# A change to a kernel

A Trainium2 kernel in raw Bass. Each change is traced through the code before it is run; then its result is given, and at the end why.

## The inputs

From the reference program:

~~~python
D_MODEL = 1024
BATCH = 1
SEQ = 512
DEPTH = 1
DEC_BATCH = 8
DEC_SEQ = 4
PAST_LEN = 4096
PAGE_SIZE = 128
MIX_DIM = D_MODEL
CONV_DIM = MIX_DIM // 2
CONV_HEADS = 8
CONV_WIDTH = 3
SSM_DIM = MIX_DIM - CONV_DIM
SSM_GROUP = 16
SSM_GROUPS = SSM_DIM // SSM_GROUP
SSM_STATE = 64
IN_DIM = 3 * CONV_DIM + SSM_DIM
N_EXPERT_GROUPS = 4
EXPERTS_PER_GROUP = 8
N_EXPERTS = N_EXPERT_GROUPS * EXPERTS_PER_GROUP
TOP_K = 2
D_EXPERT = D_MODEL // 4
N_MOD = 6
EPS = 1e-6
DT_MIN = 1e-3
DT_MAX = 1e-1
kernel_name = 'hymba_conv_s5_hmoe_adaln_step'
~~~

The reference program's inputs, by name, type and shape:

~~~text
x_prompt: float32 [1, 512, 1024]
x_sample: float32 [8, 4, 1024]
state_conv: float32 [1, 8, 2, 512]
state_ssm_re: float32 [1, 8, 32, 64]
state_ssm_im: float32 [1, 8, 32, 64]
c_prompt: float32 [1, 1024]
c_sample: float32 [8, 1024]
w_ada: float32 [1, 1024, 6144]
b_ada: float32 [1, 6144]
norm1_g: float32 [1, 1024]
norm2_g: float32 [1, 1024]
w_in: float32 [1, 1024, 2048]
conv_w: float32 [1, 3, 512]
lambda_re: float32 [1, 32, 64]
lambda_im: float32 [1, 32, 64]
log_dt: float32 [1, 32]
ssm_b_re: float32 [1, 32, 64, 16]
ssm_b_im: float32 [1, 32, 64, 16]
ssm_c_re: float32 [1, 32, 16, 64]
ssm_c_im: float32 [1, 32, 16, 64]
ssm_d: float32 [1, 512]
w_glu: float32 [1, 512, 512]
b_glu: float32 [1, 512]
out_norm_conv_g: float32 [1, 512]
out_norm_ssm_g: float32 [1, 512]
w_out: float32 [1, 1024, 1024]
w_router_group: float32 [1, 1024, 4]
b_router_group: float32 [1, 4]
w_router_expert: float32 [1, 4, 1024, 8]
b_router_expert: float32 [1, 4, 8]
w_expert_gate: float32 [1, 32, 1024, 256]
w_expert_up: float32 [1, 32, 1024, 256]
w_expert_down: float32 [1, 32, 256, 1024]
final_norm_g: float32 [1024]
~~~

## The kernel

This version passes the check below. Parts that the changes do not touch are left out, as marked.

~~~python
from contextlib import ExitStack
import math
import concourse.bass as bass
from concourse import mybir
F32 = mybir.dt.float32
BF16 = mybir.dt.bfloat16
I32 = mybir.dt.int32
ALU = mybir.AluOpType
ACT = mybir.ActivationFunctionType
AX_X = mybir.AxisListType.X
P = 128
D = 1024
KT = D // P
NP_TOK, NB, NS = 512, 8, 4
NS_TOK = NB * NS
TOK = NP_TOK + NS_TOK
# ... lines 17 to 21 left out
FT = 4
CH = 8
NC = NP_TOK // CH
YC = NB + NC
UC = YC + NB
GR, GH, ST = 32, 16, 64
# ... lines 28 to 42 left out
STREAM = [("ada", 0, None, "b0", None), ("ada", 1, None, "b1", None), ("ada", 2, None, "h0", None), ("ada", 3, None, "late", None),
          ("in", 0, None, "T", None), ("ada", 4, 0, "h0", ("ada", 2)), ("ada", 4, 1, "h1", ("ada", 2)),
          ("in", 1, None, "b0", ("ada", 0)), ("in", 2, None, "b1", ("ada", 1)), ("ada", 5, 0, "h2", ("S", (1, 3))),
          ("ada", 5, 1, "h0", ("ada", 4)), ("ada", 6, 0, "h1", ("ada", 4)), ("ada", 6, 1, "h2", ("ada", 5)),
          ("ada", 7, 0, "h0", ("ada", 5)), ("ada", 7, 1, "h1", ("ada", 6)), ("ada", 8, 0, "h2", ("ada", 6)),
          ("in", 3, None, "b0", ("zc", (3, 1))), ("ada", 8, 1, "h0", ("ada", 7)), ("ada", 9, 0, "h1", ("ada", 7)),
          ("ada", 9, 1, "h2", ("ada", 8)), ("ada", 10, 0, "h0", ("ada", 8)), ("ada", 10, 1, "h1", ("ada", 9)),
          ("ada", 11, 0, "h2", ("ada", 9)), ("ada", 11, 1, "h0", ("ada", 10)), ("out", 0, None, "b1", ("zv", (3, 1))),
          ("glu", 0, None, "h0", ("ada", 11)), ("out", 1, None, "b0", ("zb", (3, 1)))]
BUFS = ("b0", "b1", "h0", "h1", "h2", "T", "late")
BLOCK_OF = {o[:3]: (o[3], sum(r[3] == o[3] for r in STREAM[:n + 1])) for n, o in enumerate(STREAM)}
ORDER = [4, 0, 1, 2, 3]
OUT_SEQ = ["ms00", "ms01", "mc11", "hT4", "mc20", "rl4", "ms10", "ms11", "mc21", "hT0", "mc30", "rl0", "ms20", "hT1",
           "ms21", "rl1", "mc31", "ms30", "ms31", "hT2", "rl2", "hT3", "rl3"]
def bank_jobs():
    jobs = [("ada", 0, "v")]
    for i in range(4):
        jobs += [("xT", (i, 0), "a"), ("xT", (i, 1), "v")]
    jobs += [("xTs", 0, "v")]
    jobs += [("ada", c, "v") for c in range(1, 4)] + [("modT", 0, "v")]
    jobs += [("zu", (f, h), "a") for f in range(FT) for h in range(2)]
    jobs += [("WT", (r, q), "a") for r in range(2) for q in range(4)]
    jobs += [("U1", (f, h), "a") for f in range(FT) for h in range(2)]
    jobs += [("G", (e, q), "a") for q in range(4) for e in range(2)]
    jobs += [("U2", q, "av"[q % 2]) for q in range(8)]
    jobs += [("S", (r, q), "v") for q in range(4) for r in range(2)]
    for f in range(FT):
        jobs += [("zc", (f, h), "a") for h in range(2)] + [("ada", 4 + f, "a")]
    for f in range(FT):
# ... lines 72 to 78 stand in the diff
    for step in OUT_SEQ:
        kind, i = step[:2], int(step[2])
        if kind == "hT":
            jobs += [("hT", (i, 0), "a"), ("hT", (i, 1), "a")]
        elif kind == "rl":
            jobs += [("rl", i, "v")]
        else:
            jobs += [(kind, (i, int(step[3])), "a" if kind == "mc" else "v")]
    jobs += [("pos", 0, "v")]
    return jobs
JOBS = bank_jobs()
JOB_OF = {(name, key): n for n, (name, key, _) in enumerate(JOBS)}
def emptied(n):
    owner = JOBS[n][2]
    return owner, sum(o == owner for _, _, o in JOBS[:n + 1])
def build(nc, t):
    ctx = ExitStack()
    with ctx:
        def sem(name):
            return ctx.enter_context(nc.semaphore(name))
        arena_start = -(-nc.sbuf_base // 32) * 32
        arena = ctx.enter_context(nc.sbuf_tensor("arena", [P, KB(207.5)], F32))
        banks = [ctx.enter_context(nc.psum_tensor(f"bank{b}", [P, 512], F32)) for b in range(8)]
        def at(k, *shape, rows=P, dt=F32):
            n = 1
            for s in shape:
                n *= s
            words = n if dt != BF16 else (n + 1) // 2
            v = arena[0:rows, KB(k):KB(k) + words]
            if dt != F32:
                v = v.bitcast(dt)
            if len(shape) == 1:
                return v
            names = "abcd"[:len(shape)]
            return v.rearrange(f"p ({' '.join(names)}) -> p {' '.join(names)}",
                               **{names[i]: shape[i] for i in range(1, len(shape))})
        def bc3(v, shape):
            for _ in range(len(shape) - v.ndim):
                v = v.unsqueeze(v.ndim)
            return v.to_broadcast(shape)
        block_buf = {"b0": at(0, KT, 512), "b1": at(16, KT, 512), "h0": at(32, KT, 512), "h1": at(40, FT, 512),
# ... lines 120 to 126 stand in the diff
        rot_a, rot_b = at(48, NJ, NC), at(52, NJ, NC)
        rot_w = [at(56, NJ, NC), at(60, NJ, NC)]
        mod_late = at(133, 8, QC)
# ... lines 130 to 141 stand in the diff
        h2T = [at(105, KT, P), at(109, KT, P)]
        hT = at(116, KT, TOK)
        gates = at(116, 4, D)
        WT = [at(133, NJ, P), at(141, NJ, P)]
        gates_s = at(133, 4, D, rows=NS_TOK)
        CA = [at(149, NJ, CH + 1, GH), at(158, NJ, CH + 1, GH)]
        u_ph = at(167, FT, CH, UC)
        x1 = at(149, 5, D)
        fg = at(169, D)
        par = at(177, 2560)
        u_pk = at(177, GR, UC)
        sg = at(177, FT, TOK)
        mod_first = at(187, 4, QC)
        E = [at(187, NJ, NC), at(191, NJ, NC)]
        yT = at(187, FT, TOK)
        h2 = [at(187, D), at(191, D)]
# ... lines 158 to 164 stand in the diff
        sqc = at(105, FT, TOK)
        ident = at(205, P)
        small = at(205.5, 512)
        fvec = small[:, 0:FT * 7].rearrange("p (f v) -> p f v", v=7)
        one = small[:, 28:29]
# ... lines 170 to 175 left out
        ms = small[:, 384:389]
# ... lines 177 to 194 left out
        bc = par_at(4, NJ * GH)
        b_in = [bc[:, r, :].rearrange("p (j h) -> p j h", h=GH) for r in range(2)]
        c_in = [bc[:, 2 + r, :].rearrange("p (j h) -> p j h", h=GH) for r in range(2)]
# ... lines 198 to 231 left out
        xg = [at(105, D), at(109, D)]
        xT = [at(181, KT, ROWS2), at(185, KT, ROWS2)]
        yo = [at(189, D), at(193, D)]
# ... lines 235 to 237 left out
        y01 = [at(8 * i, 2, D) for i in range(5)]
        acc = [at(40 + 4 * i, D) for i in range(5)]
        x2 = [at(60 + 4 * i, D) for i in range(5)]
        junk = at(80, D)
        x1_back = [at(k, D) for k in (116, 120, 124, 133, 137)]
# ... lines 243 to 245 left out
        par_in, conv_in, wr_in, x_again = (sem(n) for n in ("par_in", "conv_in", "wr_in", "x_again"))
# ... lines 247 to 249 left out
        bank_free = {"a": sem("bank_free_act"), "v": sem("bank_free_dve")}
        dchain, achain, pchain = sem("dve_chain"), sem("act_chain"), sem("pool_chain")
        consts, small_set = sem("consts"), sem("small_set")
        silu_e, sil_ready = sem("silu_exp"), sem("sil_ready")
        ss_x, rstd_ready, xn_ready = sem("ss_x"), sem("rstd_ready"), sem("xn_ready")
# ... lines 255 to 267 stand in the diff
        msm_ready, mrstd_ready = sem("msm_ready"), sem("mrstd_ready")
        m4_scaled = sem("m4_scaled")
        x1_ready = sem("x1_ready")
        ss_x1, rstd1_ready, h2_ready = sem("ss_x1"), sem("rstd1_ready"), sem("h2_ready")
        h2_stored = [sem("h2_stored0"), sem("h2_stored1")]
        lg_ready, ex_ready, d_ready, dex_ready = sem("lg_ready"), sem("ex_ready"), sem("d_ready"), sem("dex_ready")
        moe_consts, mask_ready, route_ready = sem("moe_consts"), sem("mask_ready"), sem("route_ready")
        in_full = [[sem(f"in_full{s}_{h}") for h in range(2)] for s in range(NSLOT)]
# ... lines 276 to 292 left out
        mod_d = nc.dram_tensor("mod_rows", [ROWS, 4, D], F32, kind="Internal").ap()
        x1_d = nc.dram_tensor("x1_rows", [TOK, D], F32, kind="Internal").ap()
        h2_d = nc.dram_tensor("h2_rows", [TOK, D], F32, kind="Internal").ap()
        y_d = nc.dram_tensor("expert_rows", [2 * TOK, D], F32, kind="Internal").ap()
        def job(name, key=0):
            return JOB_OF[(name, key)]
        def bank(n):
            return banks[n % 8]
        def wait_full(eng, n):
            eng.wait_ge(bank_full, n + 1)
        def wait_emptied(eng, n):
            owner, count = emptied(n)
            eng.wait_ge(bank_free[owner], count)
# ... lines 306 to 314 left out
        def _(sp):
            sp.dma_start(cT, t["cT"]).then_inc(c_loaded, 16)
            for dst, src in ((lam, t["lam"]), (bc, t["bc"])):
                sp.dma_start(dst, src).then_inc(par_in, 16)
            sp.dma_start(fvec, t["fvec"]).then_inc(row_in, 16)
            for i, (t0, rows) in enumerate(TILES):
                src = t["x_prompt"][t0:t0 + rows, :] if i < 4 else t["x_sample"]
                sp.dma_start(x_tok[0:rows, i, :], src).then_inc(x_in[i], 16)
            def quarters(dst, row, blocks, done):
                src = row.rearrange("r (c j n) -> r c j n", c=blocks, j=4)
                for j in range(4):
                    sp.dma_start(dst[32 * j:32 * (j + 1), :, :], src[0:1, :, j, :].partition_broadcast(32)).then_inc(done, 16)
            for kind, c, part, b, after in STREAM:
                if after is not None:
                    wait_full(sp, job(*after))
# ... lines 330 to 333 left out
                sp.dma_start(block_buf[b][:, 0:kts, :], src.rearrange("p (k n) -> p k n", k=kts)).then_inc(block_in[b], 16)
# ... lines 335 to 340 left out
            def load(k):
                s = k % NSLOT
                for h in range(2):
                    sp.dma_start(slot[s][h], t["w_exp"][k][:, 2048 * h:2048 * h + 2048].rearrange("p (k n) -> p k n", k=4)
                                 ).then_inc(in_full[s][h], 16)
            def load_down(k):
                s = k % NSLOT
                for h in range(2):
                    a = KT * 512 + D * h
                    sp.dma_start(slot[s][2 + h], t["w_exp"][k][:, a:a + D]).then_inc(down_full[s], 16)
            def load_rest(p):
                for k in range(NSLOT, NE):
                    sp.wait_ge(gu_done, count(p, (k - NSLOT) // 2 + 1))
                    load(k)
                sp.wait_ge(down_done, count(p, PAIRS - 1))
                sp.dma_start(at(116, 2, D), x1_d[0:2 * P, :].rearrange("(i p) d -> p i d", i=2)).then_inc(x1_landed, 16)
                for i, (t0, n) in enumerate(TILES):
                    if i >= 2:
                        sp.dma_start(x1_back[i][0:n, :], x1_d[t0:t0 + n, :]).then_inc(x1_landed, 16)
            wait_full(sp, job("YT", (3, 1)))
            sp.wait_ge(states_ready, 1)
# ... lines 362 to 371 stand in the diff
            sp.wait_ge(x1_stored, 16 * 5)
            load(5)
            load_down(5)
            load_rest(0)
            sp.wait_ge(route_ready, 1)
            passes = sp.value_load(npass[0:1, 0:1], min_val=1, max_val=RANKS)
            with sp.If(passes > 1):
                with sp.Fori(1, passes) as p:
                    sp.wait_ge(pass_open, p + 1)
                    load(0)
                    load_down(0)
                    sp.wait_ge(x1_landed, p * 64)
                    for k in range(1, NSLOT):
                        load(k)
                        load_down(k)
                    load_rest(p)
            def store_y(i):
                t0, n = TILES[i]
                sp.wait_ge(y_ready, i + 1)
                dst = t["y_prompt"][t0:t0 + n, :] if i < 4 else t["y_sample"]
                sp.dma_start(dst, x2[i][0:n, :]).then_inc(y_out, 16)
            sp.dma_start(gates[:, 3, :], mod_d[0:1, 3, :].partition_broadcast(P)).then_inc(gt2_in, 16)
            sp.wait_ge(x1_landed, passes * 64)
            for b in range(NB):
                sp.dma_start(gates_s[NS * b:NS * (b + 1), 3, :],
                             mod_d[1 + b:2 + b, 3, :].partition_broadcast(NS)).then_inc(gt2_in, 16)
            sp.wait_ge(pass_open, passes + 1)
            for i, (t0, n) in enumerate(TILES):
                sp.dma_start(y01[i][0:n], y_d[2 * t0:2 * (t0 + n), :].rearrange("(t k) d -> t k d", k=2)).then_inc(y_in[i], 16)
            for i in range(5):
                store_y(i)
            sp.wait_ge(y_out, 16 * 5)
        @block.gpsimd
        def _(pool):
            def link(ins):
                link.n += 1
                ins.then_inc(pchain, 1)
                pool.wait_ge(pchain, link.n)
            link.n = 0
            def power(out, sums, tmp_, width, done):
                link(pool.tensor_scalar(tmp_, sums, 1.0 / width, EPS, ALU.mult, ALU.add))
                pool.tensor_tensor(out, tmp_, half[0:out.shape[0], 0:out.shape[1]], ALU.pow).then_inc(done, 1)
            link(pool.memset(ident, 0.0))
            pool.affine_select(out=ident, in_=ident, compare_op=ALU.not_equal, fill=1.0, base=0,
                               pattern=[[-1, P]], channel_multiplier=1).then_inc(consts, 1)
            pool.memset(one, 1.0).then_inc(consts, 1)
            pool.memset(small[:, 384:414], 1.0).then_inc(small_set, 1)
            link(pool.memset(half, -0.5))
# ... lines 420 to 433 stand in the diff
            pool.wait_ge(scan_done, 1)
            pool.dma_start(t["o_ssm_p"], small[:, 432:464]).then_inc(state_out, 16)
            pool.wait_ge(cv_ready, 1)
            pool.dma_start(t["o_conv_p"], cv_p[:, :, NP_TOK:NP_TOK + 2]).then_inc(state_out, 16)
            pool.dma_start(t["o_conv_s"], cv_s[:, :, :, NS:NS + 2]).then_inc(state_out, 16)
# ... lines 439 to 445 left out
            flat = gates[:, 0:3, :].rearrange("p v n -> p (v n)")
            flat_s = gates_s[:, 0:3, :].rearrange("p v n -> p (v n)")
            pool.dma_start(flat, rows[0:1, :].partition_broadcast(P)).then_inc(gates_in, 16)
            for b in range(NB):
                pool.dma_start(flat_s[NS * b:NS * (b + 1), :],
# ... lines 451 to 457 stand in the diff
            pool.dma_start(fg, t["final_g"]).then_inc(x_again, 16)
            pool.dma_start(wr, t["w_router"]).then_inc(wr_in, 16)
            pool.dma_start(br, t["b_router"]).then_inc(wr_in, 16)
            wait_full(pool, job("ss", 0))
            link(pool.memset(tri, 1.0))
# ... lines 463 to 470 left out
            pool.sem_inc(moe_consts, 1)
            pool.wait_ge(msm_ready, 1)
            pool.tensor_tensor(rstd_m, ms_m, half, ALU.pow).then_inc(mrstd_ready, 1)
            for p, i in enumerate(ORDER):
                t0, n = TILES[i]
                pool.wait_ge(ss_x1, p + 1)
                power(rstd[0:n, i:i + 1], ms[0:n, i:i + 1], ms[0:n, i:i + 1], D, rstd1_ready)
                pool.wait_ge(h2_ready, p + 1)
                pool.dma_start(h2_d[t0:t0 + n, :], h2[p % 2][0:n, :]).then_inc(h2_stored[p % 2], 16)
                pool.dma_start(x1_d[t0:t0 + n, :], x1[0:n, i, :]).then_inc(x1_stored, 16)
            wait_full(pool, job("rl", ORDER[-1]))
            for b in range(2):
                link(pool.memset(xg[b], 0.0))
            pool.wait_ge(h2_stored[0], 16 * 3)
            pool.wait_ge(h2_stored[1], 16 * 2)
            pool.wait_ge(route_ready, 1)
            passes = pool.value_load(npass[0:1, 0:1], min_val=1, max_val=RANKS)
            def gather(p, c):
# ... lines 489 to 491 left out
                pool.sem_inc(rows_go, 1)
                pool.indirect_dma_start(
                    out=xg[c % 2], out_offset=None, in_=h2_d[:, :],
                    in_offset=bass.IndirectOffsetOnAxis(ap=idx[:, c, 1:2], axis=0),
                    bounds_check=TOK - 1, oob_is_err=False).then_inc(gathered[c % 2], 16)
            def scatter(p, c):
                pool.wait_ge(ya_ready, count(p, c + 1))
                pool.wait_ge(yv_ready, count(p, c + 1))
                pool.sem_inc(rows_go, 1)
                pool.indirect_dma_start(
                    out=y_d[:, :], in_=yo[c % 2], in_offset=None,
                    out_offset=bass.IndirectOffsetOnAxis(ap=idx[:, c, 0:1], axis=0),
                    bounds_check=2 * TOK - 1, oob_is_err=False).then_inc(scattered[c % 2], 16)
# ... lines 505 to 516 left out
        def _(act):
            def link(ins):
                link.n += 1
                ins.then_inc(achain, 1)
                act.wait_ge(achain, link.n)
            link.n = 0
            def done(ins):
                ins.then_inc(bank_free["a"], 1)
# ... lines 525 to 527 left out
            for i, (t0, n) in enumerate(TILES):
# ... lines 529 to 531 left out
                nc.scalar.activation(junk_x[0:n, :], x_tok[0:n, i, :], ACT.Square,
                                     accum_out=ms[0:n, i:i + 1]).then_inc(ss_x, 1)
# ... lines 534 to 570 left out
            for f in range(FT):
                for h in range(2):
                    n = job("U1", (f, h))
                    wait_full(act, n)
                    done(nc.scalar.activation(u_cm[:, 8 * f:8 * f + 8, 4 * h:4 * h + 4, :],
                                              bank(n)[0:UC, :].rearrange("p (l g h) -> p g l h", l=4, g=8), ACT.Copy))
            wait_emptied(act, job("xTs"))
            for q in range(4):
                for e in range(2):
                    n = job("G", (e, q))
                    wait_full(act, n)
                    done(nc.scalar.activation(g_sb[:, 8 * q + e:8 * q + 8:2, :],
                                              bank(n)[0:GH, :].rearrange("p (j n) -> p j n", j=4), ACT.Copy))
            for q in range(0, 8, 2):
                n = job("U2", q)
                wait_full(act, n)
                done(nc.scalar.activation(u_pk[:, 4 * q:4 * q + 4, :],
                                          bank(n)[:, 0:4 * UC].rearrange("p (g c) -> p g c", g=4), ACT.Copy))
            def ada_late(c):
                n = job("ada", c)
                wait_full(act, n)
                done(nc.scalar.activation(mod_late[:, c - 4, :], bank(n)[:, 0:QC], ACT.Copy))
            act.wait_ge(T_built, 16 * CH)
            for f in range(FT):
                for h in range(2):
                    n = job("zc", (f, h))
                    wait_full(act, n)
                    done(nc.scalar.activation(y_conv[:, f, HTOK * h:HTOK * (h + 1)], bank(n)[:, 0:HTOK], ACT.Copy))
# ... lines 599 to 601 left out
            act.wait_ge(conv_done, 1)
            act.wait_ge(state_out, 16 * 3)
            nc.scalar.activation(sqc, y_conv, ACT.Square).then_inc(sqc_ready, 1)
            for q in range(4):
                for e in range(2):
                    n = job("Y", (q, e))
# ... lines 608 to 616 stand in the diff
                    wait_full(act, n)
                    done(nc.scalar.activation(sg[:, m, HTOK * h:HTOK * (h + 1)], bank(n)[:, 0:HTOK],
                                              ACT.Sigmoid, bias=fvec[:, m, 1:2]))
            act.wait_ge(ysm_ready, 1)
            nc.scalar.activation(sq, sg, ACT.Square).then_inc(sq_ready, 1)
            act.wait_ge(mrstd_ready, 1)
            def conv_half(i, h):
                rows = TILES[i][1]
                n, q = job("mc", (i, h)), 2 * (i + 1) + h
                wait_full(act, n)
                if q >= 4:
                    act.wait_ge(x1_ready, q - 3)
                done(nc.scalar.activation(mix_t[q % 4][0:rows, :], bank(n)[0:rows, :], ACT.Copy,
                                          scale=rstd_m[0:rows, i:i + 1]))
            def turned(i):
                p, rows = ORDER.index(i), TILES[i][1]
                if p >= 2:
                    wait_full(act, job("rl", ORDER[p - 2]))
                for h in range(2):
                    n = job("hT", (i, h))
                    wait_full(act, n)
                    done(nc.scalar.activation(h2T[p % 2][:, 4 * h:4 * h + 4, 0:rows],
                                              bank(n)[:, :].rearrange("p (k n) -> p k n", k=4)[:, :, 0:rows], ACT.Copy))
            def square(i):
                p, rows = ORDER.index(i), TILES[i][1]
# ... lines 642 to 648 stand in the diff
                nc.scalar.activation(mix_t[h][0:NS_TOK, :], bank(job("m4"))[NS_TOK * h:NS_TOK * (h + 1), :], ACT.Copy,
                                     scale=rstd_m[0:NS_TOK, 4:5]).then_inc(m4_scaled, 1)
            conv_half(0, 0)
            conv_half(0, 1)
            conv_half(1, 0)
# ... lines 654 to 676 left out
            def x_half(p, c):
# ... lines 678 to 680 left out
                copy(xT[c % 2][:, 0:4, :].rearrange("p k n -> p (k n)"), banks[0][:, :]).then_inc(xa_ready, 1)
            def silu(p, c):
# ... lines 683 to 685 left out
                nc.scalar.activation(gate_s[c % 2], banks[2 + c % 2][:, 0:DE], ACT.Silu).then_inc(gs_ready, 1)
            def y_half(p, c):
# ... lines 688 to 690 left out
                copy(yo[c % 2][:, 0:512], banks[6][:, :]).then_inc(ya_ready, 1)
            def load_next_down(c):
                for k in (2 * c + NSLOT, 2 * c + 1 + NSLOT):
                    if k < NE:
                        s = k % NSLOT
                        for h in range(2):
                            a = KT * 512 + D * h
                            act.dma_start(slot[s][2 + h], t["w_exp"][k][:, a:a + D]).then_inc(down_full[s], 16)
# ... lines 699 to 707 left out
            for i, (t0, n) in enumerate(TILES):
# ... lines 709 to 711 left out
                nc.scalar.activation(junk[0:n, :], x1_back[i][0:n, :], ACT.Square, accum_out=ms[0:n, i:i + 1]).then_inc(ss_x2, 1)
        @block.vector
        def _(dve):
            V = nc.vector
            def link(ins):
                link.n += 1
                ins.then_inc(dchain, 1)
                dve.wait_ge(dchain, link.n)
            link.n = 0
            def done(ins):
                done.n += 1
                ins.then_inc(bank_free["v"], 1)
                dve.wait_ge(bank_free["v"], done.n)
            done.n = 0
            def tt(out, a, b, op):
                link(V.tensor_tensor(out, a, b, op))
# ... lines 728 to 771 left out
            def ada_rows(c):
# ... lines 773 to 777 left out
                dve.sem_inc(mod_row_ready, 1)
# ... lines 779 to 804 left out
            for k in range(1, KT, 2):
                V.tensor_scalar(hT[:, k, 0:NP_TOK], hT[:, k, 0:NP_TOK], modT[:, KT + k, 0:1], modT[:, k, 0:1],
                                ALU.mult, ALU.add).then_inc(h_dve, 1)
            n = job("xTs")
            wait_full(dve, n)
            hs = hT[:, :, NP_TOK:TOK].rearrange("p k (b s) -> p k b s", s=NS)
            ps = bank(n)[:, 0:KT * NS_TOK].rearrange("p (k b s) -> p k b s", k=KT, b=NB)
            done(V.tensor_tensor(hs, ps, modT[:, KT:2 * KT, 1:ROWS].unsqueeze(3).to_broadcast([P, KT, NB, NS]), ALU.mult))
            tt(hs, hs, modT[:, 0:KT, 1:ROWS].unsqueeze(3).to_broadcast([P, KT, NB, NS]), ALU.add)
            dve.sem_inc(hs_ready, 1)
            tt(den, lr, lr, ALU.mult)
            tt(x_, li, li, ALU.mult)
            tt(den, den, x_, ALU.add)
# ... lines 818 to 820 left out
            tt(fr, fr, den, ALU.mult)
            tt(fi, fi, den, ALU.mult)
            cmul(bb, [bc3(fr, [P, NJ, GH]), bc3(fi, [P, NJ, GH])], b_in, tmp_at(NJ, GH))
            cmul([w for w in w_p],
                 [bc3(pw[r][:, :, CH - 1::-1], [P, NJ, CH, GH]) for r in range(2)],
                 [bb[r].unsqueeze(2).to_broadcast([P, NJ, CH, GH]) for r in range(2)], tmp_at(NJ, CH, GH))
            dve.sem_inc(w_ready, 1)
            cmul(CA, [bc3(pw[r], [P, NJ, CH + 1, GH]) for r in range(2)],
                 [c_in[r].unsqueeze(2).to_broadcast([P, NJ, CH + 1, GH]) for r in range(2)], tmp_at(NJ, CH + 1, GH), neg_im=True)
            dve.sem_inc(ca_ready, 1)
            for q in range(1, 8, 2):
                n = job("U2", q)
                wait_full(dve, n)
                done(V.tensor_copy(u_pk[:, 4 * q:4 * q + 4, :], bank(n)[:, 0:4 * UC].rearrange("p (g c) -> p g c", g=4)))
            for q in range(4):
                for r in range(2):
# ... lines 837 to 842 stand in the diff
                cur = o
            link(V.memset(E[0][:, :, 0:1], 1.0))
            link(V.memset(E[1][:, :, 0:1], 0.0))
            have = 1
            while have < NC:
# ... lines 848 to 854 left out
            tt(r8, mag, mag, ALU.mult)
            tt(r8, r8, r8, ALU.mult)
            tt(r8, r8, r8, ALU.mult)
            Sp = [S[r][:, :, NB:YC] for r in range(2)]
# ... lines 859 to 865 left out
            cmul([X[r][:, :, NB + 1:] for r in range(2)], E, rot_w, rot_b)
            for r in range(2):
                link(V.memset(X[r][:, :, NB:NB + 1], 0.0))
            for r in range(2):
                link(V.tensor_copy(st_p[:, r], X[r][:, :, NB + NC]))
            dve.sem_inc(scan_done, 1)
            dve.wait_ge(T_built, 16 * CH)
# ... lines 873 to 875 left out
            for f in range(FT):
                for h in range(2):
# ... lines 878 to 882 left out
                    if h == 1:
                        link(ins)
                        ins = V.tensor_tensor(cv_s[:, f, :, 2:], bank(n)[:, HP[1]:HTOK].rearrange("p (b s) -> p b s", s=NS),
                                              samples[:, f], ALU.mult)
                    done(ins)
            dve.wait_ge(conv_in, 16)
            dve.sem_inc(cv_ready, 1)
            for f in range(FT):
                for out, src in ((y_conv[:, f, 0:NP_TOK], lambda k: cv_p[:, f, k:k + NP_TOK]),
                                 (samples[:, f], lambda k: cv_s[:, f, :, k:k + NS])):
                    ts(out, src(0), fvec[:, f, 4:5], ALU.mult)
                    for k in (1, 2):
                        stt(out, src(k), fvec[:, f, 4 + k:5 + k], out, ALU.mult, ALU.add)
            dve.wait_ge(late_row_in, 16 * 8)
            wait_emptied(dve, job("ada", 11))
            tt(mod_late, mod_late, late_bias, ALU.add)
            stt(mod_late[:, 4:6, :], mod_late[:, 4:6, :], 1.0, g2_q, ALU.add, ALU.mult)
            dve.sem_inc(late_ready, 1)
            for f in range(FT):
                for h in range(2):
                    n = job("zb", (f, h))
                    wait_full(dve, n)
                    cols = slice(HTOK * h, HTOK * (h + 1))
                    done(V.tensor_tensor(y_conv[:, f, cols], bank(n)[:, 0:HTOK], y_conv[:, f, cols], ALU.mult))
            dve.sem_inc(conv_done, 1)
            def sum_squares(v):
                tt(v[:, 0:2, :], v[:, 0:2, :], v[:, 2:4, :], ALU.add)
                tt(v[:, 0, :], v[:, 0, :], v[:, 1, :], ALU.add)
                dve.sem_inc(squares_summed, 1)
            a4b = [bc3(a4[r], [P, NJ, NB]) for r in range(2)]
            cmul([st_s[:, r] for r in range(2)], a4b, [X[r][:, :, 0:NB] for r in range(2)], st_tmp)
            for r in range(2):
                tt(st_s[:, r], st_s[:, r], S[r][:, :, YC:UC], ALU.add)
# ... lines 916 to 935 stand in the diff
                c0 = 5 * which
                ts(ms_m[:, c0:c0 + 4], bank(n)[:, 0:4], 1.0 / (FT * P), ALU.mult, EPS, ALU.add)
                done(V.tensor_scalar(ms_m[0:NS_TOK, c0 + 4:c0 + 5], bank(n)[0:NS_TOK, 4:5], 1.0 / (FT * P), EPS,
                                     ALU.mult, ALU.add))
            mean_squares(0)
            for f in range(FT):
                ts(y_conv[:, f, :], y_conv[:, f, :], fvec[:, f, 2:3], ALU.mult)
            dve.sem_inc(yconv_ready, 1)
            wait_emptied(dve, job("gl", (FT - 1, 1)))
            tt(sg, sg, yT, ALU.mult)
            dve.sem_inc(ysm_ready, 1)
            dve.wait_ge(sq_ready, 1)
            for f in range(FT):
                ts(sg[:, f, :], sg[:, f, :], fvec[:, f, 3:4], ALU.mult)
            dve.sem_inc(ymix_ready, 1)
            sum_squares(sq)
            mean_squares(1)
            dve.sem_inc(msm_ready, 1)
# ... lines 954 to 960 left out
            dve.wait_ge(gates_in, 16 * (1 + NB))
            dve.wait_ge(x_again, 16 * 6)
            dve.wait_ge(wr_in, 32)
            def mixed_in(i):
                p, rows = ORDER.index(i), TILES[i][1]
                gt = gates if i < 4 else gates_s
                for h in range(2):
                    cols = slice(512 * h, 512 * h + 512)
                    m = mix_t[(2 * p + h) % 4][0:rows, :]
                    if i < 4:
                        n = job("ms", (i, h))
                        wait_full(dve, n)
                        wait_emptied(dve, job("mc", (i, h)))
# ... lines 974 to 986 left out
                    V.tensor_tensor(x1[0:rows, i, cols], x1[0:rows, i, cols], m, ALU.add).then_inc(x1_ready, 1)
            def modulated(i):
                p, rows = ORDER.index(i), TILES[i][1]
                gt = gates if i < 4 else gates_s
                if p >= 2:
                    dve.wait_ge(h2_stored[p % 2], 16 * (p // 2))
                    wait_full(dve, job("hT", (ORDER[p - 2], 1)))
# ... lines 994 to 1054 left out
            dve.sem_inc(route_ready, 1)
# ... lines 1056 to 1076 left out
            def x_half(p, c):
# ... lines 1078 to 1080 left out
                V.tensor_copy(xT[c % 2][:, 4:8, :].rearrange("p k n -> p (k n)"), banks[1][:, :]).then_inc(xv_ready, 1)
            def he_out(p, c):
# ... lines 1083 to 1085 left out
                V.tensor_tensor(he[c % 2], gate_s[c % 2], banks[2 + c % 2][:, DE:2 * DE], ALU.mult).then_inc(he_ready, 1)
            def he_turned(p, c):
# ... lines 1088 to 1090 left out
                V.tensor_copy(heT[c % 2].rearrange("p k n -> p (k n)"), banks[4][:, 0:2 * ROWS2]).then_inc(heT_ready, 1)
            def y_half(p, c):
# ... lines 1093 to 1095 left out
                V.tensor_copy(yo[c % 2][:, 512:1024], banks[7][:, :]).then_inc(yv_ready, 1)
            dve.sem_inc(pass_open, 1)
# ... lines 1098 to 1127 left out
            for i in range(5):
                for c in range(2):
                    V.tensor_scalar(dg[i][c], ident, wk[:, i, c:c + 1], None, ALU.mult).then_inc(dg_ready, 1)
            dve.wait_ge(gt2_in, 16 * (1 + NB))
# ... lines 1132 to 1141 left out
            def finish(i):
                rows = TILES[i][1]
                dve.wait_ge(rstd2_ready, i + 1)
                V.scalar_tensor_tensor(out=x2[i][0:rows, :], in0=x1_back[i][0:rows, :], scalar=rstd[0:rows, i:i + 1],
                                       in1=fg[0:rows, :], op0=ALU.mult, op1=ALU.mult).then_inc(y_ready, 1)
# ... lines 1147 to 1152 left out
        def _(pe):
            mm = nc.tensor.matmul
# ... lines 1155 to 1227 left out
            wait_emptied(pe, job("zu", (FT - 1, 1)))
# ... lines 1229 to 1267 left out
            pe.wait_ge(T_built, 16 * CH)
            for q in range(4):
                opened = [open_job("Y", (q, e)) for e in range(2)]
                for e, (n, bk) in enumerate(opened):
                    for j in range(4):
                        jj = 4 * q + j
                        mm(bk[0:YC, P * j:P * (j + 1)], u_pk[:, 2 * jj + e, 0:YC], T[:, 2 * jj + e, :], start=(j == 0), stop=False)
                for j in range(4):
                    jj = 4 * q + j
                    for r in range(2):
                        for e, (n, bk) in enumerate(opened):
                            half_p = slice(ST * e, ST * (e + 1))
                            ins = mm(bk[0:YC, P * j:P * (j + 1)], X[r][half_p, jj, 0:YC],
                                     CA[r][half_p, jj, 1:CH + 1, :].rearrange("p d h -> p (d h)"),
# ... lines 1282 to 1285 left out
            for f in range(FT):
                for h in range(2):
                    n, bk = open_job("YT", (f, h))
                    for l in range(4):
                        ins = nc.tensor.transpose(bk[:, YC * l:YC * (l + 1)], y_cm[:, 4 * h + l, 8 * f:8 * f + 8, :].rearrange("p g h -> p (g h)"),
                                                  ident[0:YC, 0:YC])
                    fill(n, ins)
            def squares(which, src):
                n, bk = open_job("ss", which)
                pe.wait_ge(consts, 2)
                for i, (t0, rows) in enumerate(TILES):
                    ins = mm(bk[0:rows, i:i + 1], src[:, 0, t0:t0 + rows], one, start=True, stop=True)
                fill(n, ins)
            pe.wait_ge(squares_summed, 1)
            squares(0, sqc)
            w = block_at("glu")
            for m in range(FT):
                for h in range(2):
                    n, bk = open_job("gl", (m, h))
                    for k in range(FT):
                        pe.wait_ge(gelu_done, k + 1)
                        ins = mm(bk[:, 0:HTOK], w[:, k, P * m:P * (m + 1)], yT[:, k, HTOK * h:HTOK * (h + 1)],
                                 start=(k == 0), stop=(k == FT - 1))
                    fill(n, ins)
            def mixed(name, i, h):
                t0, rows = TILES[i]
                src, k0 = {"mc": (y_conv, 0), "ms": (sg, FT)}[name]
                n, bk = open_job(name, (i, h))
                for k in range(FT):
                    ins = mm(bk[0:rows, :], src[:, k, t0:t0 + rows], wo[h][:, k0 + k, :], start=(k == 0), stop=(k == FT - 1))
# ... lines 1316 to 1318 left out
            for i, h in ((0, 0), (0, 1), (1, 0)):
                mixed("mc", i, h)
# ... lines 1321 to 1323 left out
            def mixed_samples():
                n, bk = open_job("m4")
                for k in range(FT):
                    for g in range(4):
                        src, k0 = ((y_conv, 0), (sg, FT))[g // 2]
                        ins = mm(bk[NS_TOK * g:NS_TOK * (g + 1), :], src[:, k, NP_TOK:TOK], wo[g % 2][:, k0 + k, :],
                                 start=(k == 0), stop=(k == FT - 1))
                fill(n, ins)
            def turn_tokens(i):
                p, rows = ORDER.index(i), TILES[i][1]
                pe.wait_ge(h2_ready, p + 1)
                for h in range(2):
                    n, bk = open_job("hT", (i, h))
                    for k in range(4):
                        kk = 4 * h + k
                        ins = nc.tensor.transpose(bk[:, P * k:P * k + rows], h2[p % 2][0:rows, P * kk:P * (kk + 1)],
                                                  ident[0:rows, 0:rows])
                    fill(n, ins)
            def router(i):
                p, rows = ORDER.index(i), TILES[i][1]
                n, bk = open_job("rl", i)
                wait_emptied(pe, job("hT", (i, 1)))
                pe.wait_ge(wr_in, 32)
                for k in range(KT):
# ... lines 1348 to 1362 stand in the diff
                out = bk[:, NE * i:NE * (i + 1)]
                for j in range(min(i, 4) + 1):
                    own = j == i
                    ins = mm(out, tri if own else ones_b, mask_b[:, j, :], start=(j == 0), stop=(j == min(i, 4)))
            fill(n, ins)
            wait_emptied(pe, job("pos"))
            wait_emptied(pe, job("hT", (3, 1)))
            pe.wait_ge(route_ready, 1)
            passes = pe.value_load(npass[0:1, 0:1], min_val=1, max_val=RANKS)
            def find(p, c):
# ... lines 1373 to 1375 left out
                for i in range(5):
                    for e in range(2):
                        ins = mm(banks[5][CAP * e:CAP * (e + 1), 0:2], onehot[c % 2][:, i, e, :], vtok[:, i, 2 * c + e, :],
                                 start=(i == 0), stop=(i == 4))
                ins.then_inc(idx_done, 1)
            def turn(p, c):
# ... lines 1382 to 1385 left out
                pe.sem_inc(turn_go, 1)
                for h in range(KT):
                    ins = nc.tensor.transpose(banks[h // 4][:, P * (h % 4):P * (h % 4 + 1)], xg[c % 2][:, P * h:P * (h + 1)], ident)
                ins.then_inc(tr_done, 1)
            def gate_up(p, c):
# ... lines 1391 to 1395 left out
                for h in range(2):
# ... lines 1397 to 1399 left out
                    for kk in range(4):
                        for e in range(2):
                            ins = mm(out[CAP * e:CAP * (e + 1), :], x[:, 4 * h + kk, CAP * e:CAP * (e + 1)],
                                     slot[(2 * c + e) % NSLOT][h][:, kk, :],
                                     start=(h == 0 and kk == 0), stop=(h == 1 and kk == 3))
                ins.then_inc(gu_done, 1)
            def turn_he(p, c):
# ... lines 1407 to 1409 left out
                pe.sem_inc(turn_go, 1)
                for h in range(2):
                    ins = nc.tensor.transpose(banks[4][:, ROWS2 * h:ROWS2 * (h + 1)], he[c % 2][:, P * h:P * (h + 1)], ident)
                ins.then_inc(heT_done, 1)
            def down(p, c):
# ... lines 1415 to 1421 left out
                for col in range(2):
                    for h in range(2):
                        for e in range(2):
                            ins = mm(banks[6 + col][CAP * e:CAP * (e + 1), :], heT[c % 2][:, h, CAP * e:CAP * (e + 1)],
                                     slot[(2 * c + e) % NSLOT][2 + h][:, 512 * col:512 * col + 512],
                                     start=(h == 0), stop=(h == 1))
                ins.then_inc(down_done, 1)
            with pe.Fori(0, passes) as p:
# ... lines 1430 to 1435 stand in the diff
                    if c + 1 < PAIRS:
                        turn(p, c + 1)
                    if c + 3 < PAIRS:
# ... lines 1439 to 1444 stand in the diff
                if i == 4:
                    pe.wait_ge(comb_free, 1)
                for c in range(2):
                    for h in range(2):
                        out = banks[(2 * i + h) % 8][0:rows, :] if i < 4 else banks[0][rows * h:rows * (h + 1), :]
                        ins = mm(out, dg[i][c][0:rows, 0:rows], y01[i][0:rows, c, 512 * h:512 * h + 512], start=(c == 0), stop=(c == 1))
                ins.then_inc(comb_full, 1)
OUTS = {"y_prompt": (NP_TOK, D), "y_sample": (NS_TOK, D), "o_conv_p": (P, FT, 2), "o_conv_s": (P, FT, NB, 2),
        "o_ssm_p": (P, 2 * NJ), "o_ssm_s": (P, 2 * NJ * NB)}
def kernel(**inputs):
# ... lines 1455 to 1467 left out
    w_in = x["w_in"][0].reshape(D, 4, 512)[:, [3, 1, 2, 0], :].reshape(D, 4 * 512)
# ... lines 1469 to 1471 left out
    down = x["w_expert_down"][0].reshape(NE, 2, P, D).transpose(0, 2, 1, 3).reshape(NE, P, 2 * D)
    router = np.concatenate([x["w_router_group"][0], x["w_router_expert"][0].transpose(1, 0, 2).reshape(D, NE)], 1)
# ... lines 1474 to 1514 left out
~~~

## The check

Each version is built for the chip and then run in the instruction-level simulator with its race detector on. The run must end, and the outputs must be finite and agree with the reference within bounds. A version can fail by a data race, a semaphore race, a deadlock, NaN or inf, wrong values, a read of memory that it has not written, or a refusal by the build. The simulator fills memory that was never written with NaN and refuses most reads of bytes that still belong to an earlier tile.

## Change 1, to the kernel above

~~~diff
--- before.py
+++ after.py
@@ -72,7 +72,7 @@
         jobs += [("zv", (f, h), "v") for h in range(2)] + [("ada", 8 + f, "a")]
     jobs += [("zb", (f, h), "v") for f in range(FT) for h in range(2)]
     jobs += [("Y", (q, e), "a") for q in range(4) for e in range(2)]
-    jobs += [("YT", (f, h), "v") for f in range(FT) for h in range(2)]
+    jobs += [("YT", (f, h), "a") for f in range(FT) for h in range(2)]
     jobs += [("ss", 0, "v")]
     jobs += [("gl", (m, h), "a") for m in range(FT) for h in range(2)]
     jobs += [("mc", (0, 0), "a"), ("mc", (0, 1), "a"), ("mc", (1, 0), "a"), ("ss", 1, "v"), ("m4", 0, "v")]
@@ -120,7 +120,7 @@
                      "h2": at(137, FT, 512), "T": at(80, KT, 512), "late": at(133, KT, 512)}
         def slot_at(k0, k1, k2, k3):
             return [at(k0, 4, 512), at(k1, 4, 512), at(k2, D), at(k3, D)]
-        slot = [slot_at(72, 80, 88, 92), slot_at(48, 56, 64, 68), slot_at(24, 32, 40, 44), slot_at(0, 8, 16, 20),
+        slot = [slot_at(72, 80, 88, 92), slot_at(48, 56, 64, 68), slot_at(32, 40, 24, 28), slot_at(16, 0, 8, 12),
                 slot_at(116, 133, 124, 141), slot_at(149, 157, 165, 177)]
         w_p = [at(48, NJ, CH, GH), at(56, NJ, CH, GH)]
         u_cm = at(48, GR, CH, GH, rows=UC)
@@ -130,12 +130,14 @@
         y_cm = at(48, CH, GR, GH, rows=YC)
         first_bias, g1_q = at(48, 4, QC), at(50, 2, QC)
         X = [at(64, NJ, NB + 1 + NC), at(68.6875, NJ, NB + 1 + NC)]
-        mix_t = [at(40 + 2 * n, 512) for n in range(4)]
+        mix_t = [at(195.5 + 2 * n, 512) for n in range(4)]
         silT = at(73.5, KT, 32)
         late_bias, g2_q = at(74.5, 8, QC), at(78.5, 2, QC)
         T = at(80, GR, CH * GH)
         x_tok = at(96, 5, D)
         g_sb = at(96, GR, CH * GH, rows=GH)
+        skip_t = at(114, GR, GH, rows=GH)
+        skip = at(112, 8, FT, 7, rows=GH)
         y_conv = at(96, FT, TOK)
         cv_p = at(105, FT, 2 + NP_TOK)
         cv_s = at(113.125, FT, NB, 2 + NS)
@@ -158,7 +160,7 @@
         def tmp_at(*shape):
             return at(195, *shape)
         st_s, st_tmp = at(132, 2, NJ, NB), at(114, NJ, NB)
-        junk_x, junk_m = at(116, D), at(195.5, D)
+        junk_x = at(116, D)
         w_tmp = at(200, NJ, GH)
         S = [at(195, NJ, UC), at(200, NJ, UC)]
         sq = at(195.5, FT, TOK)
@@ -255,13 +257,14 @@
         h_act, h_dve = sem("h_act"), sem("h_dve")
         ang_ready, sin_ready = sem("ang_ready"), sem("sin_ready")
         bbar_ready, w_ready, ca_ready = sem("bbar_ready"), sem("w_ready"), sem("ca_ready")
+        skip_in, g_ready = sem("skip_in"), sem("g_ready")
         T_zero, T_built = sem("T_zero"), sem("T_built")
         scan_done, states_ready, state_out = sem("scan_done"), sem("states_ready"), sem("state_out")
         cv_ready, conv_done = sem("cv_ready"), sem("conv_done")
         mod_row_ready, late_ready = sem("mod_row_ready"), sem("late_ready")
         gt2_in, mod_stored = sem("gt2_in"), sem("mod_stored")
         gates_in = sem("gates_in")
-        yT_ready, gelu_done, ysm_ready = sem("yT_ready"), sem("gelu_done"), sem("ysm_ready")
+        sample_gelu, gelu_done, ysm_ready = sem("sample_gelu"), sem("gelu_done"), sem("ysm_ready")
         sqc_ready, sq_ready, ymix_ready = sem("sqc_ready"), sem("sq_ready"), sem("ymix_ready")
         squares_summed = sem("squares_summed")
         yconv_ready = sem("yconv_ready")
@@ -362,10 +365,13 @@
             for k in (0, 1):
                 load(k)
                 load_down(k)
-            sp.wait_ge(x1_ready, 10)
-            for k in (2, 3):
-                load(k)
-                load_down(k)
+            wait_full(sp, job("gl", (FT - 1, 1)))
+            load(2)
+            wait_full(sp, job("mc", (3, 1)))
+            load(3)
+            wait_full(sp, job("ms", (3, 1)))
+            load_down(2)
+            load_down(3)
             sp.wait_ge(h2_ready, 5)
             load(4)
             load_down(4)
@@ -420,14 +426,15 @@
             pool.memset(u_ph, 0.0).then_inc(consts, 1)
             pool.wait_ge(ss_x, 5)
             power(rstd, ms, rstd, D, rstd_ready)
-            wait_emptied(pool, job("xTs"))
+            wait_full(pool, job("zu", (FT - 1, 1)))
+            pool.dma_start(skip.rearrange("h g f v -> h g (f v)"),
+                           t["fvec"].rearrange("(g h) f v -> h g (f v)", h=GH)).then_inc(skip_in, 16)
             pool.dma_start(cv_s[:, :, :, 0:2], t["conv_state"]).then_inc(conv_in, 16)
             for r in range(2):
                 pool.dma_start(X[r][:, :, 0:NB], t["h0"][r]).then_inc(h0_in, 16)
-            wait_full(pool, job("zu", (FT - 1, 1)))
             pool.memset(T, 0.0).then_inc(T_zero, 1)
             pool.wait_ge(T_zero, 1)
-            wait_emptied(pool, job("G", (1, 3)))
+            pool.wait_ge(g_ready, 1)
             for l in range(CH):
                 pool.dma_start(T[GH * l:GH * (l + 1), :, GH * l:CH * GH],
                                g_sb[:, :, 0:(CH - l) * GH]).then_inc(T_built, 16)
@@ -451,7 +458,7 @@
                                rows[1 + b:2 + b, :].partition_broadcast(NS)).then_inc(gates_in, 16)
             pool.wait_ge(states_ready, 1)
             pool.dma_start(t["o_ssm_s"], st_s.rearrange("p r j b -> p (r j b)")).then_inc(state_out, 16)
-            pool.wait_ge(yT_ready, FT)
+            pool.wait_ge(gelu_done, FT)
             for i, (t0, n) in enumerate(TILES):
                 src = t["x_prompt"][t0:t0 + n, :] if i < 4 else t["x_sample"]
                 pool.dma_start(x1[0:n, i, :], src).then_inc(x_again, 16)
@@ -608,9 +615,18 @@
                     wait_full(act, n)
                     done(nc.scalar.activation(y_cm[:, :, 8 * q + e:8 * q + 8:2, :].rearrange("p l g h -> p g l h"),
                                               bank(n)[0:YC, :].rearrange("p (g l h) -> p g l h", g=4, l=CH), ACT.Copy))
+            act.wait_ge(states_ready, 1)
             for f in range(FT):
-                act.wait_ge(yT_ready, f + 1)
-                nc.scalar.activation(yT[:, f, :], yT[:, f, :], ACT.Gelu_apprx_tanh).then_inc(gelu_done, 1)
+                for h in range(2):
+                    n = job("YT", (f, h))
+                    wait_full(act, n)
+                    pv = bank(n)[:, 0:4 * YC].rearrange("p (l c) -> p l c", l=4)
+                    if h == 0:
+                        nc.scalar.activation(yT[:, f, NP_TOK:TOK].rearrange("p (b s) -> p s b", s=NS), pv[:, :, 0:NB],
+                                             ACT.Gelu_apprx_tanh).then_inc(sample_gelu, 1)
+                    done(nc.scalar.activation(yT[:, f, 0:NP_TOK].rearrange("p (c l) -> p l c", l=CH)[:, 4 * h:4 * h + 4],
+                                              pv[:, :, NB:YC], ACT.Gelu_apprx_tanh))
+                act.sem_inc(gelu_done, 1)
             for m in range(FT):
                 for h in range(2):
                     n = job("gl", (m, h))
@@ -642,7 +658,10 @@
                 act.wait_ge(x1_ready, 2 * p + 2)
                 if p > 0:
                     act.wait_ge(rstd1_ready, p)
-                nc.scalar.activation(junk_m[0:rows, :], x1[0:rows, i, :], ACT.Square,
+                if p >= 2:
+                    act.wait_ge(h2_stored[p % 2], 16 * (p // 2))
+                    wait_full(act, job("hT", (ORDER[p - 2], 1)))
+                nc.scalar.activation(h2[p % 2][0:rows, :], x1[0:rows, i, :], ACT.Square,
                                      accum_out=ms[0:rows, i:i + 1]).then_inc(ss_x1, 1)
             wait_full(act, job("m4"))
             for h in range(2):
@@ -837,6 +856,13 @@
                     n = job("S", (r, q))
                     wait_full(dve, n)
                     done(V.tensor_copy(S[r][:, 4 * q:4 * q + 4, :], bank(n)[:, 0:4 * UC].rearrange("p (j c) -> p j c", j=4)))
+            dve.wait_ge(skip_in, 16)
+            for f in range(FT):
+                tt(skip_t[:, 8 * f:8 * f + 8, :], ident[0:GH, 0:GH].unsqueeze(1).to_broadcast([GH, 8, GH]),
+                   skip[:, :, f, 0:1].to_broadcast([GH, 8, GH]), ALU.mult)
+            wait_emptied(dve, job("G", (1, 3)))
+            tt(g_sb[:, :, 0:GH], g_sb[:, :, 0:GH], skip_t, ALU.add)
+            dve.sem_inc(g_ready, 1)
             cur = [cos_a, sin_a]
             for o in (ph[0], ph[1], ph[0]):
                 cmul(o, cur, cur, x_)
@@ -916,20 +942,6 @@
             dve.sem_inc(states_ready, 1)
             dve.wait_ge(sqc_ready, 1)
             sum_squares(sqc)
-            for f in range(FT):
-                for h in range(2):
-                    n = job("YT", (f, h))
-                    wait_full(dve, n)
-                    pv = bank(n)[:, 0:4 * YC].rearrange("p (l c) -> p l c", l=4)
-                    ls = slice(4 * h, 4 * h + 4)
-                    if h == 0:
-                        link(V.scalar_tensor_tensor(
-                            out=yT[:, f, NP_TOK:TOK].rearrange("p (b s) -> p s b", s=NS), in0=u_ph[:, f, 0:NS, 0:NB],
-                            scalar=fvec[:, f, 0:1], in1=pv[:, :, 0:NB], op0=ALU.mult, op1=ALU.add))
-                    done(V.scalar_tensor_tensor(
-                        out=yT[:, f, 0:NP_TOK].rearrange("p (c l) -> p l c", l=CH)[:, ls], in0=u_ph[:, f, ls, NB:YC],
-                        scalar=fvec[:, f, 0:1], in1=pv[:, :, NB:YC], op0=ALU.mult, op1=ALU.add))
-                dve.sem_inc(yT_ready, 1)
             def mean_squares(which):
                 n = job("ss", which)
                 wait_full(dve, n)
@@ -1348,15 +1360,23 @@
                     ins = mm(bk[0:rows, 0:NG + NE], h2T[p % 2][:, k, 0:rows], wr[:, k, :],
                              start=(k == 0), stop=(k == KT - 1))
                 fill(n, ins)
+            def keep_busy(spare, times):
+                pe.wait_ge(x_again, 16 * 6)
+                for _ in range(times):
+                    mm(spare[:, :], ident, fg[:, 0:512], start=True, stop=True)
             mixed_samples()
             for step in OUT_SEQ:
                 kind, i = step[:2], int(step[2])
+                if step == "hT3":
+                    wait_emptied(pe, job("rl", 3) + 2 - 8)
+                    keep_busy(bank(job("rl", 3) + 2), 2)
                 if kind == "hT":
                     turn_tokens(i)
                 elif kind == "rl":
                     router(i)
                 else:
                     mixed(kind, i, int(step[3]))
+            keep_busy(bank(job("rl", 3) + 2), 6)
             pe.wait_ge(mask_ready, 1)
             n, bk = open_job("pos")
             for i in range(6):
@@ -1430,6 +1450,7 @@
                 pe.wait_ge(pass_open, p + 1)
                 for c in range(3):
                     find(p, c)
+                keep_busy(banks[6], 3)
                 turn(p, 0)
                 for c in range(PAIRS):
                     gate_up(p, c)
@@ -1439,6 +1460,7 @@
                         find(p, c + 3)
                     turn_he(p, c)
                     down(p, c)
+            keep_busy(banks[2], 9)
             for i, (t0, rows) in enumerate(TILES):
                 pe.wait_ge(dg_ready, 2 * i + 2)
                 pe.wait_ge(y_in[i], 16)
~~~

### Trace

1. Hunks in order.
   - JOBS: the eight `YT` jobs change owner from "v" to "a".
   - Slots 2 and 3 are re-laid over 0-48 KiB. `mix_t` moves to 195.5. `skip_t` (114) and `skip` (112) are new. `junk_m` goes.
   - Semaphores: `skip_in`, `g_ready` and `sample_gelu` are new; `yT_ready` goes.
   - SP: the loads of slots 2 and 3 are split over `gl`, `mc(3,1)` and `ms(3,1)`.
   - Pool: skip DMA added, wait on `zu(3,1)` moved up, `g_ready` replaces the wait on `G`, `gelu_done` replaces `yT_ready`.
   - ACT: GELU straight from the `YT` banks; `square` writes into `h2`.
   - DVE: skip added into `g_sb`; the `YT` block is removed.
   - PE: `keep_busy` dummy matmuls in four places.

2. Bank accounting. Does `emptied` still match? ACT calls `done` once per (f,h) between its `Y` and `gl` loops, which is the "a" order in JOBS. The DVE loses eight `done` calls and eight "v" jobs. The sample GELU reads the bank with no `done` of its own, but the prompt GELU follows it on a FIFO engine. Counts agree.

3. Slots. `at(k,4,512)` is 8 KiB and `at(k,D)` is 4 KiB. Slot 2 holds 32-40, 40-48, 24-28, 28-32; slot 3 holds 16-24, 0-8, 8-12, 12-16. `glu` sits in h0 from 32 and its last reader is `gl(3,1)`; the old `mix_t` at 40-48 has gone. So `load(2)` is ordered. `wo[0]` is b1 (16-32) and `wo[1]` is b0 (0-16). `mc` reads k 0..3, which is 16-24 and 0-8; `mixed_samples` runs before OUT_SEQ, and `mc31` is the last `mc`. `load(3)` writes exactly those bytes. The upper halves 24-32 and 8-16 wait for `ms(3,1)`, the last `ms`. Closed.

4. `mix_t` at 195.5-203.5 lies on `sq` (195.5-204) and S (195-205). ACT first writes it after `mrstd_ready`, which follows `msm_ready`, hence `mean_squares(1)` and the PE read of `sq`. S was last read before `states_ready`. `yo[1]` (193-197) overlaps, but it is written in the expert loop, after routing has consumed every x1. Names in left-out lines cannot be checked.

5. Skip. `skip` is 224 words, 112-112.875; `cv_s` starts at 113.125; `skip_t` is 512 words, 114-116; `g_sb` ends at 112. Do these meet live `x_tok` (96-116)? The DMA waits for `zu(3,1)` to be full, later on PE than the `xT` and `xTs` transposes, and Pool has already waited for `ss_x` 5. `cv_p` (105-113.03) covers `skip`, but the DVE writes it after its `T_built` wait, itself behind `g_ready`. Channel p = 16g+h gives `skip[h,g,f,0]`, and group 8f+g matches `u_cm`. Lag 0 is `g_sb[:,:,0:16]`, so the diagonal adds D·u for each l, samples included. `wait_emptied(dve, job("G", (1, 3)))` covers the last G job. Shapes [16,8,16] agree, and every input starts at partition 0. The added links make the RAW on `skip_t` safe.

6. Does `g_ready` close a cycle? The DVE reaches it after the S copies, which need U2 and not T. Pool's skip DMA needs only zu. ACT waits for `T_built` after its U2 copies. No cycle.

7. ACT GELU block. `act.wait_ge(states_ready, 1)` guards yT (187-195.5) against E and S. The DVE increments it before its `sqc_ready` wait, so there is no cycle. Views: `pv[:, :, 0:NB]` is [P,4,8] against "p s b" [P,4,8]; the prompt part is [P,4,64] on both sides. Legal.

   What orders the PE reads of yT? The write is `done(nc.scalar.activation(yT[:, f, 0:NP_TOK]...))`, then `act.sem_inc(gelu_done, 1)`. The old line attached the increment: `nc.scalar.activation(yT[:, f, :], ...).then_inc(gelu_done, 1)`. ACT's `done` as printed is only `ins.then_inc(bank_free["a"], 1)`; the DVE's `done` goes on with `dve.wait_ge(bank_free["v"], done.n)`. So no printed wait stands between the activation and the bare `sem_inc`. The Trainium skill, on PSUM, states that a sequencer-only instruction waits for prior instructions to be dispatched, not completed, and that an increment on one is not a completion signal.

8. Trip by hand. f=0: activations for YT(0,0) samples, YT(0,0) prompt and YT(0,1) go to the queue, then `gelu_done` becomes 1, possibly with the last still running. f=1 and f=2 are alike. f=3: the YT(3,1) activation is dispatched and `gelu_done` becomes 4 at once. PE in `gl(0,0)`, k=3: `pe.wait_ge(gelu_done, k + 1)` passes, and the matmul reads `yT[:, 3, 0:272]`, whose elements with l 4..7 that activation is still writing.

   Could another wait cover it? `open_job` for `gl(0,0)` can only need job n-8: the jobs between are `ss 0` and YT(3,1) back to YT(0,1), so n-8 is YT(0,1). That says nothing of YT(3,1). Squares and `ss 0` concern `sqc`. `sample_gelu` is incremented four times and no printed line waits on it. `gl(0,1)` needs YT(1,0), also too early.

   Lines 525-527 follow ACT's `done` and are left out; `done` keeps no counter there, so a wait on its own count is not shown.

9. Other readers of `gelu_done`: Pool `wait_ge(gelu_done, FT)` before loading x1 (149-169) and fg (169-173). That needs the PE readers of CA and u_ph finished, which `YT` being full gives. Harmless.

10. `square` into `h2[p % 2]`: for p>=2 it waits for `h2_stored` and for hT of tile p-2. At p=2 (tile 1) x1_ready 6 needs ms11, which PE issues after hT4, so no cycle. The DVE overwrites `h2` only behind `rstd1_ready`.

11. `keep_busy`. Let N be rl3: the target bank is that of N+2, last used by N-6. Counting back, hT3 is N-2 and N-1, rl2 is N-3, hT2 is N-5 and N-4, ms31 is N-6, and its drain is awaited. `fg` waits for `x_again` 96. `banks[2]` after the loop: `turn_he` of the last pair follows `he_out` of earlier ones. `banks[6]` in the loop rests on `pass_open`, whose later increments are left out. A 512-column fp32 output fills one bank.

12. Weighing. Space, counts, the skip algebra and the dummy matmuls hold as far as printed. The unclosed access is the PE read of yT against ACT's GELU writes, ordered only by a bare sequencer increment. The race detector should report it at the `gl` matmuls, whatever the timing. The forecast is a data race.

Verdict before the run: it fails with a data race (chance of passing: 10 in 100).

### Result

The version failed with a data race.

~~~text
RaceCondition: Single-core race (core 0)
READ(arena) without proper synchronization with prior op WRITE(arena) which is Activation instruction #95, but this READ is only synchronized with Activation instructions through #93.
Prior Instruction I-1009 : ACT Activation out=[dt.float32@arena_set+48416:[[53120, 128], [1, 4], [8, 64]]] in=[dt.float32@bank0_set+8:[[512, 128], [72, 4], [1, 64]], 0, 1, 0] func=ActivationFunctionType.Gelu_apprx_tanh  update:S[bank_free_act]++1
Current Instruction I-4143 :  PE Matmult wait:S[gelu_done]>=2 out=[dt.float32@bank7_set:[[512, 128], [1, 272]]] in=[dt.float32@arena_set+48416:[[53120, 128], [1, 272]], dt.float32@arena_set+8704:[[53120, 128], [1, 128]]] start_tensor_calc=False stop_tensor_calc=False tile_size=(128, 128) tile_position=(0, 0) 
~~~

## Trying a fix

Steps 7 and 8 found this: `act.sem_inc(gelu_done, 1)` does not wait for completion. Here matmul I-4143, at `gelu_done>=2`, reads block 1 of `yT`, written by #95, I-1009, the prompt GELU of YT(1,0). ACT must await its own `bank_free` count, which covers both halves and samples, before the increment.

~~~diff
--- before.py
+++ after.py
@@ -627,4 +627,5 @@
                     done(nc.scalar.activation(yT[:, f, 0:NP_TOK].rearrange("p (c l) -> p l c", l=CH)[:, 4 * h:4 * h + 4],
                                               pv[:, :, NB:YC], ACT.Gelu_apprx_tanh))
+                wait_emptied(act, job("YT", (f, 1)))
                 act.sem_inc(gelu_done, 1)
             for m in range(FT):
~~~

The count for YT(f,1) is reached only when that GELU completes, behind the sample GELU and the first half on the same engine, so each `gelu_done` step now covers its whole block. ACT waits only on work it has already issued, and its order matches JOBS, so no cycle arises. No space or count changes. The remaining risk is a second fault in the new space layout or in the dummy matmuls, some of whose guards are left out. Chance of passing: 86 in 100.

The patched version passed the check.

The run confirms that waiting for ACT's own `bank_free` count before `gelu_done` closes the reported race; the patched version was not run on a chip. This cures the fault. ACT's sequencer now stops at the end of each f until that f's last GELU completes. PE could instead wait at `gl` with `wait_emptied(pe, job("YT", (k, 1)))`. The new layout and the dummy matmuls passed along with it, but no run tested them alone.

## Why change 1 failed

The deciding rule is the one on the Trainium skill's PSUM page: a sequencer-only increment waits for earlier instructions to be dispatched, not completed. Before the change the increment sat on the producer, `nc.scalar.activation(yT[:, f, :], ...).then_inc(gelu_done, 1)`, so each step of `gelu_done` meant a finished block. With the bare increment, PE on a chip could read yT before the GELU write has landed (not run).

The trace in hindsight. The forecast was right. Steps 7 and 8 decided it: the bare `sem_inc` against the attached one, and the bank wait of `gl(0,0)` reaching only YT(0,1). Step 8 follows k=3 by hand; the message reports the same fault at k=1, on the h=0 write. The doubt over the lines left out after ACT's `done` is settled: they give PE no order over that write. Steps 4 and 11 rested partly on left-out lines; the patched version keeps the placement and dummy matmuls they examined, and it passed.

To carry over. When a bare `sem_inc` is to signal that earlier engine instructions have finished, check whether the engine first waits for their completion; if not, find which attached semaphore the consumer waits on, and how far any bank-reuse wait reaches.
